# A change to a kernel

A Trainium2 kernel in Tile. Each change is traced through the code before it is run; then its result is given, and at the end why.

## The inputs

From the reference program:

~~~python
D_MODEL = 1024
BATCH = 1
SEQ = 512
DEPTH = 2
DEC_BATCH = 8
DEC_SEQ = 1
PAST_LEN = 2048
PAGE_SIZE = 128
N_A_LAYERS = DEPTH // 2
N_B_LAYERS = DEPTH - N_A_LAYERS
HEAD_DIM = 64
N_HEADS = D_MODEL // HEAD_DIM
N_KV_HEADS = 4
GROUP = N_HEADS // N_KV_HEADS
ROT_DIM = HEAD_DIM // 4
ROPE_THETA = 500000.0
WINDOW = 128
BLOCK = 128
CONV_WIDTH = 3
FFN_HIDDEN = -(-8 * D_MODEL // (3 * 256)) * 256
PLE_DIM = 256
RMS_EPS = 1e-6
NEG_INF = -1e30
kernel_name = "yoco_shortconv_swa_sink_decoder_step"
_drawn_inputs = setup_inputs
def setup_inputs(seed: int = 0) -> dict:
    key = jax.random.key(seed)
    ks = iter(jax.random.split(key, 40))
    f32 = jnp.float32
    def nrm(shape, scale):
        return jax.random.normal(next(ks), shape, f32) * scale
    w_buf = min(WINDOW, PAST_LEN)
    qw = N_HEADS * HEAD_DIM
    kvw = N_KV_HEADS * HEAD_DIM
    return {
        "x_prompt": nrm((BATCH, SEQ, D_MODEL), 1.0),
        "x_sample": nrm((DEC_BATCH, DEC_SEQ, D_MODEL), 1.0),
        "state_conv": nrm((N_A_LAYERS, DEC_BATCH, CONV_WIDTH - 1, D_MODEL), 1.0),
        "cache_k_win": nrm((DEC_BATCH, w_buf, N_KV_HEADS, HEAD_DIM), 1.0),
        "cache_v_win": nrm((DEC_BATCH, w_buf, N_KV_HEADS, HEAD_DIM), 1.0),
        "p_prompt": nrm((DEPTH, BATCH, SEQ, PLE_DIM), 1.0),
        "p_sample": nrm((DEPTH, DEC_BATCH, DEC_SEQ, PLE_DIM), 1.0),
        "norm_mix_g": 1.0 + nrm((DEPTH, D_MODEL), 0.02),
        "norm_ffn_g": 1.0 + nrm((DEPTH, D_MODEL), 0.02),
        "norm_ple_g": 1.0 + nrm((DEPTH, D_MODEL), 0.02),
        "kv_norm_g": 1.0 + nrm((D_MODEL,), 0.02),
        "final_norm_g": 1.0 + nrm((D_MODEL,), 0.02),
        "conv_w_in": nrm((N_A_LAYERS, D_MODEL, 3 * D_MODEL), D_MODEL ** -0.5),
        "conv_w": nrm((N_A_LAYERS, CONV_WIDTH, D_MODEL), CONV_WIDTH ** -0.5),
        "conv_w_out": nrm((N_A_LAYERS, D_MODEL, D_MODEL), D_MODEL ** -0.5),
        "w_k": nrm((D_MODEL, kvw), D_MODEL ** -0.5),
        "w_v": nrm((D_MODEL, kvw), D_MODEL ** -0.5),
        "w_q": nrm((N_B_LAYERS, D_MODEL, qw), D_MODEL ** -0.5),
        "sinks": nrm((N_B_LAYERS, N_HEADS), 0.5),
        "w_o": nrm((N_B_LAYERS, qw, D_MODEL), qw ** -0.5),
        "ffn_w_gate": nrm((DEPTH, D_MODEL, FFN_HIDDEN), D_MODEL ** -0.5),
        "ffn_w_up": nrm((DEPTH, D_MODEL, FFN_HIDDEN), D_MODEL ** -0.5),
        "ffn_w_down": nrm((DEPTH, FFN_HIDDEN, D_MODEL), FFN_HIDDEN ** -0.5),
        "ple_w_proj": nrm((DEPTH, PLE_DIM, D_MODEL), PLE_DIM ** -0.5),
        "ple_w_gate": nrm((DEPTH, D_MODEL, D_MODEL), D_MODEL ** -0.5),
    }
def setup_inputs(seed=0):
    import zlib
    import numpy as np
    out = dict(_drawn_inputs(seed))
    spreads = {}
    factors = {'norm_ffn_g': 3.933,
     'norm_ple_g': 64.0,
     'kv_norm_g': 8.374,
     'final_norm_g': 7.779,
     'sinks': 24.807}
    for name, (base, spread) in spreads.items():
        noise = np.random.default_rng([zlib.crc32(name.encode()), seed]).standard_normal(out[name].shape)
        drawn = base * np.exp(spread * noise) if base else spread * noise
        out[name] = __import__('jax').numpy.asarray(drawn.astype(out[name].dtype))
    for name, factor in factors.items():
        out[name] = (out[name] * factor).astype(out[name].dtype)
    return out
~~~

## The kernel

This version passes the check below. Lines that stand in the diff are not repeated here, as marked.

~~~python
from contextlib import ExitStack
import numpy as np
import concourse.bacc as bacc
import concourse.bass as bass
import concourse.tile as tile
from concourse import mybir
from concourse.bass_utils import run_bass_kernel_spmd
# ... lines 8 to 13 stand in the diff
D = 1024
S = 512
NB = 8
T = S + NB
TH = T // 2
KD = D // 128
FF = 2816
MF = FF // 128
PLE = 256
KP = PLE // 128
HD = 64
NH = 16
NKV = 4
GR = NH // NKV
WIN = 128
PAST = 2048
ROT = 16
# ... lines 31 to 36 stand in the diff
        cp = ctx.enter_context(tc.tile_pool(name="const", bufs=1))
        ap = ctx.enter_context(tc.tile_pool(name="acts", bufs=1))
        tp = ctx.enter_context(tc.tile_pool(name="temps", bufs=6))
        sp = ctx.enter_context(tc.tile_pool(name="small", bufs=4))
        wr = ctx.enter_context(tc.tile_pool(name="wraw", bufs=3))
        wp = ctx.enter_context(tc.tile_pool(name="wpair", bufs=4))
        pp = ctx.enter_context(tc.tile_pool(name="ps2", bufs=1, space=bass.MemoryType.PSUM))
        pq = ctx.enter_context(tc.tile_pool(name="ps1", bufs=1, space=bass.MemoryType.PSUM))
# ... lines 45 to 51 stand in the diff
        banks = {"tags": "ABC", "i": 0}
        def ps2(name):
            tags = banks["tags"]
            banks["i"] += 1
            return pp.tile([128, 2, 512], F32, tag=tags[banks["i"] % len(tags)], name=name)
        def ps1(name, shape=None):
# ... lines 58 to 74 stand in the diff
        DTAGS = ["E2", "E3", "E4", "E5", "E0", "E1"] + [f"D{i}" for i in range(3, 11)]
        def dpairs(n, first, name):
            out, i = [], first
            while len(out) < n:
                tag = DTAGS[i]
                i += 1
                w = 1 if tag[0] == "E" else 2
                t = slot(tag, [128, w, 2, T], F32R, f"{name}{tag}")
                out += [(t[:, q, 0, :], t[:, q, 1, :]) for q in range(w)]
            return out[:n]
        def split_to(pair, src):
            A.copy(pair[0], src)
            V.tensor_tensor(pair[1], src, pair[0].bitcast(F32), ALU.subtract)
        def prep(pair, n, k):
            A.mul(pair[0], h[k], gain(n, k))
            V.scalar_tensor_tensor(pair[1], h[k], gain(n, k), pair[0].bitcast(F32), ALU.mult, ALU.subtract)
        def wsplit(w, name, step=8, dst=None):
            kt = w.shape[1]
            res = []
            for k0 in range(0, kt, step):
                n = min(step, kt - k0)
                raw = wr.tile([128, 8, 128], F32, tag="raw", name=f"{name}r{k0}")
                nc.sync.dma_start(raw[:, :n], w[:, k0:k0 + n, :])
                for q0 in range(0, n, 4):
                    q = min(4, n - q0)
                    if dst is None:
                        pr = wp.tile([128, 2, 4, 128], F32R, tag="pair", name=f"{name}p{k0 + q0}")
                    else:
                        pr = dst[:, :, k0 + q0:k0 + q0 + q]
                    A.copy(pr[:, 0, :q], raw[:, q0:q0 + q])
                    V.tensor_tensor(pr[:, 1, :q], raw[:, q0:q0 + q], pr[:, 0, :q].bitcast(F32), ALU.subtract)
                    res += [(pr[:, 0, i, :], pr[:, 1, i, :]) for i in range(q)]
            return res
        def dense(w, xs, name, mid=None, ws=None):
            ps = ps2(name)
# ... lines 110 to 116 stand in the diff
                    for c in range(2):
                        TE.matmul(ps[:, c, :TH], l, r[:, c * TH:(c + 1) * TH],
                                  start=(k == 0 and i == 0), stop=(k == n - 1 and i == 2))
            return ps[:, :, :TH]
# ... lines 121 to 134 stand in the diff
                x, acc = h[k][:, self.cols], self.acc[:, :self.w]
                if self.n == 0:
                    A.activation(acc, x, AF.Square)
                else:
                    sq = temp(f"sq{self.name}{k}")[:, :self.w]
# ... lines 140 to 176 stand in the diff
        def after(m, norm, nids, pairs):
            norm.add(m)
# ... lines 179 to 191 stand in the diff
        convw = const("convw", [128, 3, KD])
        cstate = const("cstate", [128, KD, 2, NB])
        tabc = const("tabc", [128, T])
        tabs = const("tabs", [128, T])
# ... lines 196 to 216 stand in the diff
            V.scalar_tensor_tensor(c[:, 1:S], u[:, 0:S - 1], w[1], c[:, 1:S], ALU.mult, ALU.add)
            V.scalar_tensor_tensor(c[:, 2:S], u[:, 0:S - 2], w[0], c[:, 2:S], ALU.mult, ALU.add)
            V.scalar_tensor_tensor(c[:, S:], cstate[:, j, 1, :], w[1], c[:, S:], ALU.mult, ALU.add)
            V.scalar_tensor_tensor(c[:, S:], cstate[:, j, 0, :], w[0], c[:, S:], ALU.mult, ALU.add)
# ... lines 221 to 227 stand in the diff
            dp = slot("DP", [128, KP, 2, T], F32R, f"p{i}")
            pe = [(dp[:, q, 0, :], dp[:, q, 1, :]) for q in range(KP)]
            hid = dpairs(MF, 0, f"hid{i}")
            for m in range(MF):
                pg = dense(a["w_gate"][i, m], fx, f"g{i}{m}", nf.finish if m == 0 else None)
                t = temp(f"tg{i}{m}")
                V.tensor_tensor(halves(t), pg, halves(nf.r), ALU.mult)
                A.activation(t, t, AF.Silu)
                pu = dense(a["w_up"][i, m], fx, f"u{i}{m}")
                u = temp(f"tu{i}{m}")
                V.tensor_tensor(halves(u), pu, halves(nf.r), ALU.mult)
                V.tensor_tensor(u, t, u, ALU.mult)
                split_to(hid[m], u)
            for q in range(KP):
                pt = temp(f"pt{i}{q}")
                nc.sync.dma_start(pt, a["pT"][i, :, q, :])
                split_to(pe[q], pt)
            px = [xpair(k, f"px{i}{k}") for k in range(KD)]
            nq = Norm(f"q{i}")
            for m in range(KD):
                pd = dense(a["w_down"][i, m], hid, f"d{i}{m}")
                resid(m, pd, nq, ((N_PLE0, N_PLE1)[i],), (px,))
            return px, pe, nq
        fx = [xpair(k, f"fx0{k}") for k in range(KD)]
        nf = Norm("f0")
        for m in range(KD):
            po = dense(a["w_out"][m], yx, f"po{m}")
            resid(m, po, nf, (N_FFN0,), (fx,))
# ... lines 256 to 265 stand in the diff
            V.tensor_tensor(h[m], h[m], t, ALU.add)
            after(m, nk, (N_KV, N_MIX1), (kx, mx))
        dp = slot("DP", [128, 2, T], F32, "rope")
        cr, sr = dp[:, 0, :], dp[:, 1, :]
        shuf = list(range(8, 16)) + list(range(0, 8)) + list(range(16, 32))
        ksm = cp.tile([128, 2, NB], F32, tag="ksm", name="ksm")
        vsm = cp.tile([128, 2, NB], F32, tag="vsm", name="vsm")
        qsm = cp.tile([128, 8, NB], F32, tag="qsm", name="qsm")
# ... lines 274 to 293 stand in the diff
            pk = dense(a["w_k"][p], kx, f"k{p}", nk.finish if p == 0 else None)
            if p == 0:
                r = nk.r
                V.tensor_tensor(cr, tabc, r, ALU.mult)
                V.tensor_tensor(sr, tabs, r, ALU.mult)
            t = rope(pk, f"k{p}", cp.tile([128, T], F32, tag="k32", name="k32") if p else None)
            nc.sync.dma_start(o["kw"][:, p, :], t[:, S - WIN:])
            G.tensor_copy(ksm[:, p, :], t[:, S:])
            kt32.append(t)
        vt = []
        for p in range(2):
            pv = dense(a["w_v"][p], kx, f"v{p}")
            t = cp.tile([128, T], F32, tag="r2", name="vt1") if p else temp("vt0")
            V.tensor_tensor(halves(t), pv, halves(r), ALU.mult)
            nc.sync.dma_start(o["vw"][:, p, :], t[:, S - WIN:])
            G.tensor_copy(vsm[:, p, :], t[:, S:])
            vt.append(t)
# ... lines 311 to 317 stand in the diff
            V.tensor_tensor(vv[:, 1, :, 0::2, :], ps, vv[:, 0, :, 0::2, :].bitcast(F32), ALU.subtract)
            return vv.rearrange("p x n e d -> p x n (e d)")
        vv0 = vsplit(0, "D9")
        kk0 = ksplit(0, "D8", kt32[0])
        qx = [None] * 8
        def qtile(t_):
# ... lines 324 to 335 stand in the diff
            w = nk_ * 128
            nm_ = f"{p}{n}{e}"
            ps = pp.tile([128, 4, 256], F32, tag="C", name=f"s{nm_}")
            for j in range(4):
                for i in range(2):
                    TE.matmul(ps[:, j, :w], qx[4 * p + j][:, e, n * 128:(n + 1) * 128], kt[:, e, i, kc],
                              start=(i == 0), stop=(i == 1))
            P = slot(f"E{e}", [128, 4, 256], F32, f"P{nm_}")
            mxs = sp.tile([128, 4], F32, tag="mxs", name=f"mxs{nm_}")
            for j in range(4):
                V.tensor_tensor_reduce(P[:, j, :w], ps[:, j, :w], mask[:, 256 - w:], 1.0, -3e38,
                                       ALU.add, ALU.max, mxs[:, j:j + 1])
            sk = sinkb[:, 8 * p + 4 * e:8 * p + 4 * e + 4]
            V.tensor_tensor(mxs, mxs, sk, ALU.max)
            nmx = sp.tile([128, 4], F32, tag="nmx", name=f"nmx{nm_}")
            V.tensor_scalar(nmx, mxs, -1.0, None, ALU.mult)
            es = sp.tile([128, 4], F32, tag="es", name=f"es{nm_}")
            V.tensor_tensor(es, sk, mxs, ALU.subtract)
            A.activation(es, es, AF.Exp)
            sm = sp.tile([128, 4], F32, tag="sm", name=f"sm{nm_}")
            for j in range(4):
                A.activation(P[:, j, :w], P[:, j, :w], AF.Exp, bias=nmx[:, j:j + 1], accum_out=sm[:, j:j + 1])
# ... lines 358 to 364 stand in the diff
                for j in range(4):
                    TE.transpose(pt[:, j * 128:(j + 1) * 128], P[:, j, c * 128:(c + 1) * 128], ident)
                A.copy(PT[0][:, c], pt)
                V.tensor_tensor(PT[1][:, c], pt, PT[0][:, c].bitcast(F32), ALU.subtract)
            for c in range(nk_):
                b = n - nk_ + 1 + c
                for i, (x, y) in enumerate(((0, 0), (0, 1), (1, 0))):
                    TE.matmul(po, vv[:, x, b, e * HD:e * HD + 128], PT[y][:, c],
                              start=(e == 0 and c == 0 and i == 0), stop=(e == 1 and c == nk_ - 1 and i == 2))
        def attn(p, kt, vv, oh, ol):
            for n in range(4):
                po = pq.tile([128, 512], F32, tag="o", bufs=1, name=f"av{p}{n}")
                for e in range(2):
                    unit(p, n, e, kt, vv, po)
                po = po.rearrange("p (j c) -> p j c", j=4)
                c = slice(n * 128, (n + 1) * 128)
                A.copy(oh[:, :, c], po)
                V.tensor_tensor(ol[:, :, c], po, oh[:, :, c].bitcast(F32), ALU.subtract)
        def otiles(p, th, tl):
            return slot(th, [128, 4, T], F32R, f"oh{p}"), slot(tl, [128, 4, T], F32R, f"ol{p}")
        for t_ in range(4):
            qtile(t_)
        banks["tags"] = "AB"
        o0 = otiles(0, "D3", "D10")
        attn(0, kk0, vv0, *o0)
        for t_ in range(4, 8):
            qtile(t_)
        kk1 = ksplit(1, "D4", kt32[1])
        vv1 = vsplit(1, "D5")
        ks = slot("D6", [128, 2, NB, WIN + 2], F32, "ks")
        for p in range(2):
            nc.sync.dma_start(ks[:, p, :, :WIN], a["kc"][:, p, :, :])
            G.tensor_copy(ks[:, p, :, WIN], ksm[:, p, :])
        vc = slot("D7", [128, NB, 256], F32, "vc")
        nc.sync.dma_start(vc, a["vc"])
# ... lines 400 to 406 stand in the diff
            for j in range(4):
                for e in range(2):
                    rows = slice(e * HD, (e + 1) * HD)
                    c0 = 8 * p + 4 * e + j
                    G.tensor_copy(qe[rows, c0:c0 + 7 * 144 + 1:144], qsm[rows, 4 * p + j, :])
            for b in range(NB):
                TE.matmul(psx[:, :WIN + 1], qe[:, b * 128:(b + 1) * 128], ks[:, p, b, :WIN + 1],
                          start=(p == 0 and b == 0), stop=(p == 1 and b == NB - 1))
        mxs = sp.tile([128, 1], F32, tag="smx", name="smx")
        V.tensor_reduce(mxs, psx[:, :WIN + 1], AX.X, ALU.max)
        V.tensor_tensor(mxs, mxs, sinkr, ALU.max)
        nmx = sp.tile([128, 1], F32, tag="snm", name="snm")
        V.tensor_scalar(nmx, mxs, -1.0, None, ALU.mult)
        es = sp.tile([128, 1], F32, tag="ses", name="ses")
        A.activation(es, sinkr, AF.Exp, bias=nmx)
        sm = sp.tile([128, 1], F32, tag="ssm", name="ssm")
        P = slot("X2", [128, T], F32, "sP")
        A.activation(P[:, :WIN + 1], psx[:, :WIN + 1], AF.Exp, bias=nmx, accum_out=sm)
# ... lines 425 to 444 stand in the diff
                src = sov[rows, p, :, 4 * e:4 * e + 4].rearrange("p b j -> p j b")
                A.copy(oh[rows, :, S:], src)
                V.tensor_tensor(ol[rows, :, S:], src, oh[rows, :, S:].bitcast(F32), ALU.subtract)
        attn(1, kk1, vv1, *o1)
        for m in range(KD):
            po = dense(a["w_o"][m, :, 0:4], [(o0[0][:, j], o0[1][:, j]) for j in range(4)], f"o0{m}")
            V.tensor_tensor(halves(h[m]), halves(h[m]), po, ALU.add)
        fx = [xpair(k, f"fx1{k}") for k in range(KD)]
        nf = Norm("f1")
        for m in range(KD):
            po = dense(a["w_o"][m, :, 4:8], [(o1[0][:, j], o1[1][:, j]) for j in range(4)], f"o1{m}")
# ... lines 456 to 483 stand in the diff
                products(ps[:, 1, :TH], wj[m], pe, cols)
                V.tensor_tensor(t, ps[:, 1, :TH], t, ALU.mult)
# ... lines 486 to 494 stand in the diff
    "cs": (128, KD, 2 + 2 * NB),
    "kw": (128, 2, WIN + NB),
    "vw": (128, 2, WIN + NB),
    "kc": (128, 2, NB, WIN),
    "vc": (WIN - 1, NB, 256),
}
def _wtiles(w):
    kin, kout = w.shape[-2:]
    w = w.reshape(w.shape[:-2] + (kin // 128, 128, kout // 128, 128))
    n = w.ndim - 4
    return w.transpose(tuple(range(n)) + (n + 2, n + 1, n, n + 3))
def _fmajor(x):
    t, f = x.shape
    return x.reshape(t, f // 128, 128).transpose(2, 1, 0)
def _tables():
    half = ROT // 2
    inv = np.power(np.float64(THETA), -np.arange(half, dtype=np.float64) / half).astype(np.float32)
    pos = np.concatenate([np.arange(S), np.full(NB, PAST)]).astype(np.float32)
    ang = (pos[:, None] * inv[None, :]).astype(np.float64)
    cos, sin = np.cos(ang).astype(np.float32).T, np.sin(ang).astype(np.float32).T
    c = np.ones((128, T), np.float32)
    s = np.zeros((128, T), np.float32)
    for b in (0, HD):
        c[b:b + half], c[b + half:b + ROT] = cos, cos
        s[b:b + half], s[b + half:b + ROT] = -sin, sin
    q = np.arange(WIN)[:, None]
    k = np.arange(2 * WIN)[None, :]
    ok = (q + WIN - k >= 0) & (q + WIN - k <= WIN)
    return c, s, np.where(ok, 0.0, NEG).astype(np.float32)
def _layout(i):
    i = {k: np.asarray(v) for k, v in i.items()}
    r = {}
    r["xT"] = _fmajor(np.concatenate([i["x_prompt"][0], i["x_sample"][:, 0]], 0))
    r["pT"] = np.stack([_fmajor(np.concatenate([i["p_prompt"][l, 0], i["p_sample"][l, :, 0]], 0)) for l in range(2)])
    w_in = i["conv_w_in"][0].reshape(D, 3, KD, 128)[:, [1, 2, 0]]
    r["w_in"] = _wtiles(w_in.transpose(0, 2, 1, 3).reshape(D, 3 * D))
    r["w_out"] = _wtiles(i["conv_w_out"][0])
    r["w_gate"] = _wtiles(i["ffn_w_gate"])
    r["w_up"] = _wtiles(i["ffn_w_up"])
    r["w_down"] = _wtiles(i["ffn_w_down"])
    r["w_pgate"] = _wtiles(i["ple_w_gate"])
    r["w_proj"] = _wtiles(i["ple_w_proj"])
    r["w_k"] = _wtiles(i["w_k"])
    r["w_v"] = _wtiles(i["w_v"])
    wq = i["w_q"][0].reshape(D, 2, 2, GR, HD).transpose(0, 1, 3, 2, 4).reshape(D, D)
    r["w_q"] = _wtiles(wq)
    wo = i["w_o"][0].reshape(2, 2, GR, HD, D).transpose(0, 2, 1, 3, 4).reshape(D, D)
    r["w_o"] = _wtiles(wo)
    g = np.stack([i["norm_mix_g"][0], i["norm_ffn_g"][0], i["norm_ple_g"][0], i["kv_norm_g"],
                  i["norm_mix_g"][1], i["norm_ffn_g"][1], i["norm_ple_g"][1], i["final_norm_g"]])
    r["gains"] = g.reshape(8, KD, 128).transpose(2, 0, 1)
    r["convw"] = i["conv_w"][0].reshape(3, KD, 128).transpose(2, 0, 1)
    r["cstate"] = i["state_conv"][0].reshape(NB, 2, KD, 128).transpose(3, 2, 1, 0)
    r["kc"] = i["cache_k_win"].reshape(NB, WIN, 2, 128).transpose(3, 2, 0, 1)
    r["vc"] = i["cache_v_win"].reshape(NB, WIN, 256).transpose(1, 0, 2)
    r["sinkb"] = np.broadcast_to(i["sinks"][0], (128, NH))
    r["sinkr"] = np.tile(i["sinks"][0], NB).reshape(128, 1)
    r["ident"] = np.eye(128, dtype=np.float32)
    r["tabc"], r["tabs"], r["mask"] = _tables()
    return {k: np.ascontiguousarray(v) for k, v in r.items()}
def kernel(**inputs):
    arrays = _layout(inputs)
    nc = bacc.Bacc("TRN2", target_bir_lowering=False, num_devices=1)
    a = {k: nc.dram_tensor(f"in_{k}", v.shape, mybir.dt.from_np(v.dtype), kind="ExternalInput").ap()
         for k, v in arrays.items()}
    o = {k: nc.dram_tensor(f"out_{k}", s, F32, kind="ExternalOutput").ap() for k, s in _OUTS.items()}
    _program(nc, a, o)
    res = run_bass_kernel_spmd(nc, [{f"in_{k}": v for k, v in arrays.items()}], core_ids=[0]).results[0]
    res = {k: np.asarray(res[f"out_{k}"]) for k in _OUTS}
    y = res["y"].transpose(2, 1, 0).reshape(T, D)
    cs = res["cs"].transpose(2, 1, 0).reshape(2 + 2 * NB, D)
    kw = res["kw"].transpose(2, 1, 0).reshape(WIN + NB, NKV, HD)
    vw = res["vw"].transpose(2, 1, 0).reshape(WIN + NB, NKV, HD)
    ksw = res["kc"].transpose(2, 3, 1, 0).reshape(NB, WIN, NKV, HD)
    vsw = np.concatenate([res["vc"].transpose(1, 0, 2).reshape(NB, WIN - 1, NKV, HD), vw[WIN:][:, None]], 1)
    c = np.ascontiguousarray
    return (c(y[:S][None]), c(y[S:][:, None]), c(cs[:2][None, None]),
            c(np.stack([cs[2 + NB:], cs[2:2 + NB]], 1)[None]),
            c(kw[:WIN][None]), c(vw[:WIN][None]), c(ksw), c(vsw))
~~~

## The check

Each version is built for the chip and then run in the instruction-level simulator with its race detector on. The run must end, and the outputs must be finite and agree with the reference within bounds. A version can fail by a data race, a semaphore race, a deadlock, NaN or inf, wrong values, a read of memory that it has not written, or a refusal by the build. The simulator fills memory that was never written with NaN and refuses most reads of bytes that still belong to an earlier tile. Tile gives a tile its slot at its first write; tiles of one tag take their slots in the order in which the code first writes them, while other ready work may be reordered; a deadlock over slots is found when the kernel is built.

## Change 1, to the kernel above

~~~diff
--- before.py
+++ after.py
@@ -8,6 +8,7 @@
 F32 = mybir.dt.float32
 F32R = mybir.dt.float32r
 I32 = mybir.dt.int32
+BF16 = mybir.dt.bfloat16
 AF = mybir.ActivationFunctionType
 ALU = mybir.AluOpType
 AX = mybir.AxisListType
@@ -31,6 +32,7 @@
 THETA = 500000.0
 EPS = 1e-6
 NEG = -1e30
+WARM = 9
 N_MIX0, N_FFN0, N_PLE0, N_KV, N_MIX1, N_FFN1, N_PLE1, N_FIN = range(8)
 def _program(nc, a, o):
     with tile.TileContext(nc) as tc, ExitStack() as ctx:
@@ -45,7 +47,7 @@
         V, A, G, TE = nc.vector, nc.scalar, nc.gpsimd, nc.tensor
         def const(name, shape):
             t = cp.tile(shape, F32, tag=name, name=name)
-            G.dma_start(t, a[name])
+            nc.sync.dma_start(t, a[name])
             return t
         def temp(name, dt=F32, shape=None):
             return tp.tile(shape or [128, T], dt, tag="t", name=name)
@@ -58,17 +60,26 @@
             return pq.tile(shape or [128, 512], F32, tag="b", bufs=1, name=name)
         def halves(t):
             return t.rearrange("p (a c) -> p a c", a=2)
-        gains = const("gains", [128, 8, KD])
+        def slot(tag, shape, dt, name):
+            return ap.tile(shape, dt, tag=tag, name=name)
+        warm = sp.tile([128, 1], F32, tag="warm", bufs=1, name="warm")
+        G.memset(warm, 0.0)
+        A.copy(warm, warm)
+        zero = slot("E0", [128, 512], BF16, "zero")
+        G.memset(zero, 0.0)
+        pw = ps1("warmup")
+        for _ in range(WARM):
+            TE.matmul(pw, zero[:, :128], zero, start=True, stop=True)
         h = [cp.tile([128, T], F32, tag=f"h{k}", name=f"h{k}") for k in range(KD)]
         nc.sync.dma_start(h[0], a["xT"][:, 0, :])
-        ones = cp.tile([128, 1], F32, tag="ones", name="ones")
+        gains = cp.tile([128, 8, KD], F32, tag="gains", name="gains")
+        A.dma_start(gains, a["gains"])
+        ones = cp.tile([128, 128], F32, tag="ones", name="ones")
         G.memset(ones, 1.0 / D)
         g8 = cp.tile([128, KD], F32, tag="g8", name="g8")
         V.tensor_scalar(g8, gains[:, N_MIX1, :], HD ** -0.5, None, ALU.mult)
         def gain(n, k):
             return g8[:, k:k + 1] if n == N_MIX1 else gains[:, n, k:k + 1]
-        def slot(tag, shape, dt, name):
-            return ap.tile(shape, dt, tag=tag, name=name)
         def xpair(i, name):
             t = slot(f"X{i}", [128, 2, T], F32R, name)
             return t[:, 0, :], t[:, 1, :]
@@ -110,7 +121,7 @@
             ws = ws or wsplit(w, name)
             n = len(ws)
             for k in range(n):
-                if mid and k == 5:
+                if mid and k == 4:
                     mid()
                 (wh, wl), (xh, xl) = ws[k], xs[k]
                 for i, (l, r) in enumerate(((wh, xh), (wh, xl), (wl, xh))):
@@ -121,14 +132,14 @@
         def products(ps, ws, xs, cols, mid=None):
             n = len(ws)
             for k in range(n):
-                if mid and k == 5:
+                if mid and k == 4:
                     mid()
                 (wh, wl), (xh, xl) = ws[k], xs[k]
                 for i, (l, r) in enumerate(((wh, xh), (wh, xl), (wl, xh))):
                     TE.matmul(ps, l, r[:, cols], start=(k == 0 and i == 0), stop=(k == n - 1 and i == 2))
         class Norm:
-            def __init__(self, name, cols=slice(0, T), tag="r"):
-                self.name, self.cols, self.tag, self.n = name, cols, tag, 0
+            def __init__(self, name, cols=slice(0, T)):
+                self.name, self.cols, self.n = name, cols, 0
                 self.w = cols.stop - cols.start
                 self.acc = cp.tile([128, T], F32, tag="r2" if cols.start else "acc", name=f"acc{name}")
             def add(self, k):
@@ -140,37 +151,46 @@
                     A.activation(sq, x, AF.Square)
                     V.tensor_tensor(acc, acc, sq, ALU.add)
                 self.n += 1
-            def finish(self):
-                nm_, w = self.name, self.w
-                q = 104 if w == T else 52
-                nq = w // q
-                ms = ps1(f"ms{nm_}", [128, 16])
-                for c in range(nq):
-                    TE.matmul(ms[:q, c:c + 1], self.acc[:, c * q:(c + 1) * q], ones, start=True, stop=True)
-                x, yi, y, e = (sp.tile([128, 8], d, tag=f"n{i}", bufs=1, name=f"n{i}{nm_}")[:q, :nq]
-                               for i, d in enumerate((F32, I32, F32, F32)))
-                V.tensor_scalar(x, ms[:q, :nq], EPS, None, ALU.add)
+            def newton(self, x, yi, y, e):
                 V.tensor_scalar(yi, x.bitcast(I32), 1, None, ALU.logical_shift_right)
                 V.tensor_scalar(y.bitcast(I32), yi, -1.0, 1597463007.0, ALU.mult, ALU.add)
                 for _ in range(3):
                     V.scalar_tensor_tensor(e, y, -0.5, y, ALU.mult, ALU.mult)
                     V.tensor_tensor(e, e, x, ALU.mult)
                     V.scalar_tensor_tensor(y, e, 1.5, y, ALU.add, ALU.mult)
+            def finish(self, half=None):
+                nm_ = f"{self.name}{half}"
+                if not half:
+                    self.r = cp.tile([128, T], F32, tag="r", name=f"r{nm_}")
+                x, yi, e = temp(f"x{nm_}"), temp(f"yi{nm_}", I32), temp(f"e{nm_}")
+                halves_ = (0, 1) if half is None else (half,)
+                for c in halves_:
+                    cols = slice(c * TH, (c + 1) * TH)
+                    ms = pq.tile([128, 512], F32, tag="ob"[c], name=f"ms{nm_}{c}")[:, :TH]
+                    TE.matmul(ms, ones, self.acc[:, cols], start=True, stop=True)
+                    V.tensor_scalar(x[:, cols], ms, EPS, None, ALU.add)
+                cols = slice(halves_[0] * TH, (halves_[-1] + 1) * TH)
+                self.newton(x[:, cols], yi[:, cols], self.r[:, cols], e[:, cols])
+            def finish_short(self):
+                nm_, w = self.name, self.w
+                q, at = 88, (0, 86, 172)
+                nq = len(at)
+                ms = ps1(f"ms{nm_}", [128, 16])
+                for c, t0 in enumerate(at):
+                    TE.matmul(ms[:q, c:c + 1], self.acc[:, t0:t0 + q], ones[:, :1], start=True, stop=True)
+                x, yi, y, e = (sp.tile([128, 8], d, tag=f"n{i}", bufs=1, name=f"n{i}{nm_}")[:q, :nq]
+                               for i, d in enumerate((F32, I32, F32, F32)))
+                V.tensor_scalar(x, ms[:q, :nq], EPS, None, ALU.add)
+                self.newton(x, yi, y, e)
                 yr = sp.tile([128, 2, 8], F32R, tag="nr", bufs=1, name=f"nr{nm_}")
                 V.tensor_copy(yr[:q, 0, :nq], y)
                 V.tensor_tensor(yr[:q, 1, :nq], y, yr[:q, 0, :nq].bitcast(F32), ALU.subtract)
-                r = self.r = cp.tile([128, T], F32, tag=self.tag, name=f"r{nm_}")
-                n0 = min(nq, 4)
-                for lo, hi, tag in ((0, n0, "o"), (n0, nq, "b")):
-                    if lo == hi:
-                        continue
-                    ps = pq.tile([128, 512], F32, tag=tag, name=f"rb{nm_}{lo}")
-                    for c in range(lo, hi):
-                        for i in range(2):
-                            TE.matmul(ps[:, (c - lo) * q:(c - lo + 1) * q],
-                                      yr[:q, i, c:c + 1].broadcast_to([q, 128]), identr[:q, :q],
-                                      start=(i == 0), stop=(i == 1))
-                    A.copy(r[:, lo * q:hi * q], ps[:, :(hi - lo) * q])
+                ps = pq.tile([128, 512], F32, tag="o", name=f"rb{nm_}")
+                for c, t0 in enumerate(at):
+                    for i in range(2):
+                        TE.matmul(ps[:, t0:t0 + q], yr[:q, i, c:c + 1].broadcast_to([q, 128]), identr[:q, :q],
+                                  start=(i == 0), stop=(i == 1))
+                self.r = ps[:, :w]
         def resid(m, ps, norm, nid, pair):
             V.tensor_tensor(halves(h[m]), halves(h[m]), ps, ALU.add)
             after(m, norm, nid, pair)
@@ -179,13 +199,22 @@
             for nid, pr in zip(nids, pairs):
                 prep(pr[m], nid, m)
         cx = [xpair(k, f"cx{k}") for k in range(KD)]
-        nm = Norm("c")
+        w00 = wsplit(a["w_in"][0], "w00", 4)
         prep(cx[0], N_MIX0, 0)
-        w00 = wsplit(a["w_in"][0], "w00", 4)
         for k in range(1, KD):
             nc.sync.dma_start(h[k], a["xT"][:, k, :])
         for k in range(1, KD):
             prep(cx[k], N_MIX0, k)
+        w01 = wsplit(a["w_in"][1], "w01")
+        nm = Norm("c")
+        sq = [temp(f"sqg{q}") for q in range(2)]
+        for q in range(5):
+            A.activation(sq[min(q, 1)], h[q], AF.Square)
+            if q:
+                G.tensor_tensor(sq[0], sq[0], sq[1], ALU.add)
+        for k in range(5, KD):
+            nm.add(k)
+        V.tensor_tensor(nm.acc, nm.acc, sq[0], ALU.add)
         ident = const("ident", [128, 128])
         identr = cp.tile([128, 128], F32R, tag="identr", name="identr")
         A.copy(identr, ident)
@@ -196,21 +225,24 @@
         mask = const("mask", [128, 2 * WIN])
         sinkb = const("sinkb", [128, NH])
         sinkr = const("sinkr", [128, 1])
-        for k in range(KD):
-            nm.add(k)
         cs = cp.tile([128, KD, 2 + 2 * NB], F32, tag="cs", name="cs")
         G.tensor_copy(cs[:, :, 2 + NB:], cstate[:, :, 1, :])
         yx = dpairs(KD, 0, "y")
         for j in range(KD):
             pc = dense(a["w_in"][3 * j], cx, f"pc{j}", ws=w00 if j == 0 else None)
-            px_ = dense(a["w_in"][3 * j + 1], cx, f"px{j}", nm.finish if j == 0 else None)
+            px_ = dense(a["w_in"][3 * j + 1], cx, f"px{j}", nm.finish if j == 0 else None, w01 if j == 0 else None)
             if j == 0:
                 r = nm.r
                 r2 = cp.tile([128, T], F32, tag="r2", name="r2")
                 V.tensor_tensor(r2, r, r, ALU.mult)
             u = temp(f"u{j}")
-            V.tensor_tensor(halves(u), px_, halves(r2), ALU.mult)
-            V.tensor_tensor(halves(u), pc, halves(u), ALU.mult)
+            if j == 0:
+                A.copy(halves(u), pc)
+                V.tensor_tensor(halves(u), px_, halves(u), ALU.mult)
+                V.tensor_tensor(u, u, r2, ALU.mult)
+            else:
+                V.tensor_tensor(halves(u), px_, halves(r2), ALU.mult)
+                V.tensor_tensor(halves(u), pc, halves(u), ALU.mult)
             w = [convw[:, q, j:j + 1] for q in range(3)]
             c = temp(f"c{j}")
             A.mul(c, u, w[2])
@@ -221,7 +253,12 @@
             G.tensor_copy(cs[:, j, :2 + NB], u[:, S - 2:])
             V.tensor_tensor(c, c, r, ALU.mult)
             pb = dense(a["w_in"][3 * j + 2], cx, f"pb{j}")
-            V.tensor_tensor(halves(c), pb, halves(c), ALU.mult)
+            if j == 0:
+                b0 = temp("b0")
+                A.copy(halves(b0), pb)
+                V.tensor_tensor(c, b0, c, ALU.mult)
+            else:
+                V.tensor_tensor(halves(c), pb, halves(c), ALU.mult)
             split_to(yx[j], c)
         nc.sync.dma_start(o["cs"], cs)
         def ffn(i, fx, nf):
@@ -256,10 +293,15 @@
         px, pe, nq = ffn(0, fx, nf)
         kx, mx = dpairs(KD, 0, "kx"), dpairs(KD, 7, "mx")
         nk = Norm("k")
-        for m in range(KD):
-            pg = dense(a["w_pgate"][0, m], px, f"pg0{m}", nq.finish if m == 0 else None)
+        pg = {}
+        for i in range(KD + 2):
+            if i < KD:
+                pg[i] = dense(a["w_pgate"][0, i], px, f"pg0{i}", nq.finish if i == 0 else None)
+            m = i - 2
+            if m < 0:
+                continue
             t = temp(f"tq0{m}")
-            V.tensor_tensor(halves(t), pg, halves(nq.r), ALU.mult)
+            V.tensor_tensor(halves(t), pg[m], halves(nq.r), ALU.mult)
             A.activation(t, t, AF.Sigmoid)
             pj = dense(a["w_proj"][0, m], pe, f"pj0{m}")
             V.tensor_tensor(halves(t), pj, halves(t), ALU.mult)
@@ -274,20 +316,23 @@
         def rope(ps, name, t=None):
             q = temp(f"{name}a")
             V.stream_shuffle(halves(q), ps, shuf)
-            V.tensor_tensor(q, q, sr, ALU.mult)
+            G.tensor_tensor(q, q, sr, ALU.mult)
             t = temp(f"{name}b") if t is None else t
             V.tensor_tensor(halves(t), ps, halves(cr), ALU.mult)
-            V.tensor_tensor(t, t, q, ALU.add)
+            G.tensor_tensor(t, t, q, ALU.add)
             return t
-        def dup(dst, src, e):
-            nc.sync.dma_start(dst[(1 - e) * HD:(2 - e) * HD].bitcast(F32), src[e * HD:(e + 1) * HD].bitcast(F32))
+        def move(dst, d, src, e):
+            nc.sync.dma_start(dst[d * HD:(d + 1) * HD].bitcast(F32), src[e * HD:(e + 1) * HD].bitcast(F32))
+        def stage(t, name):
+            x = tuple(temp(f"{name}{i}", F32R) for i in "hl")
+            split_to(x, t)
+            return x
         def ksplit(p, tag, t):
             kt = slot(tag, [128, 2, 2, T], F32R, f"kk{p}")
-            for e in range(2):
-                rows = slice(e * HD, (e + 1) * HD)
-                A.copy(kt[rows, e, 0], t[rows])
-                V.tensor_tensor(kt[rows, e, 1], t[rows], kt[rows, e, 0].bitcast(F32), ALU.subtract)
-                dup(kt[:, e], kt[:, e], e)
+            for i, x in enumerate(stage(t, f"ks{p}")):
+                for e in range(2):
+                    for d in range(2):
+                        move(kt[:, e, i], d, x, e)
             return kt
         kt32 = []
         for p in range(2):
@@ -311,7 +356,7 @@
         def vsplit(p, tag):
             vv = slot(tag, [128, 2, 4, 3, HD], F32R, f"vv{p}")
             G.memset(vv[:, :, :, 1, :].bitcast(F32), 0.0)
-            ps = ps1(f"vps{p}", [128, 4, 2, HD])
+            ps = ps2(f"vps{p}")[:, 0].rearrange("p (n e d) -> p n e d", n=4, e=2)
             for n in range(4):
                 TE.transpose(ps[:, n].rearrange("p e d -> p (e d)"), vt[p][:, n * 128:(n + 1) * 128], ident)
             A.copy(vv[:, 0, :, 0::2, :], ps)
@@ -324,12 +369,10 @@
             qx[t_] = q2 = slot(f"X{t_}", [128, 2, T], F32R, f"q{t_}")
             t = rope(dense(a["w_q"][t_], mx, f"q{t_}"), f"q{t_}")
             G.tensor_copy(qsm[:, t_, :], t[:, S:])
-            lo = temp(f"qlo{t_}", F32R)
+            hi, lo = stage(t, f"qs{t_}")
             for e in range(2):
-                rows = slice(e * HD, (e + 1) * HD)
-                A.copy(q2[rows, e], t[rows])
-                V.tensor_tensor(lo[rows], t[rows], q2[rows, e].bitcast(F32), ALU.subtract)
-                dup(q2[:, e], lo, e)
+                move(q2[:, e], e, hi, e)
+                move(q2[:, e], 1 - e, lo, e)
         def unit(p, n, e, kt, vv, po):
             nk_ = 1 if n == 0 else 2
             kc = slice(max(n - 1, 0) * 128, (n + 1) * 128)
@@ -358,7 +401,12 @@
             V.tensor_tensor(sm, sm, es, ALU.add)
             V.reciprocal(sm, sm)
             for j in range(4):
-                V.tensor_scalar(P[:, j, :w], P[:, j, :w], sm[:, j:j + 1], None, ALU.mult)
+                if j in (1, 2):
+                    A.mul(P[:, j, :w], P[:, j, :w], sm[:, j:j + 1])
+                elif j == 3:
+                    G.tensor_scalar(P[:, j, :w], P[:, j, :w], sm[:, j:j + 1], 1.0, ALU.mult, ALU.mult)
+                else:
+                    V.tensor_scalar(P[:, j, :w], P[:, j, :w], sm[:, j:j + 1], None, ALU.mult)
             PT = [slot(f"E{2 + 2 * e + i}", [128, 2, 512], F32R, f"PT{nm_}{i}") for i in range(2)]
             for c in range(nk_):
                 pt = ps1(f"pt{nm_}{c}")
@@ -400,7 +448,8 @@
         nc.sync.dma_start(o["kc"], ks[:, :, :, 1:WIN + 1])
         nc.sync.dma_start(o["vc"], vc[1:])
         o1 = otiles(1, "D8", "D9")
-        psx = ps1("psx")
+        pse = ps2("pse")
+        psx, pst = pse[:, 0], pse[:, 1]
         for p in range(2):
             qe = slot(f"X{p}", [128, NB * 128], F32, f"qe{p}")
             G.memset(qe, 0.0)
@@ -425,20 +474,28 @@
         V.tensor_tensor(sm, sm, es, ALU.add)
         V.reciprocal(sm, sm)
         V.tensor_scalar(P[:, :WIN + 1], P[:, :WIN + 1], sm, None, ALU.mult)
-        pst = ps1("pst")
         TE.transpose(pst[:, :128], P[:, :128], ident)
         TE.matmul(pst[:, 128:256], P[:, WIN:WIN + 1].broadcast_to([128, 128]), ident, start=True, stop=True)
-        pts = slot("X3", [128, 2, T], F32, "sPT")[:, 0, :]
-        V.tensor_copy(pts[:, :256], pst[:, :256])
-        pso = ps1("pso", [128, 2, NB, 8])
-        sov = cp.tile([128, 2, NB, 8], F32, tag="so", name="so")
+        pt8 = slot("X3", [128, NB, 128], F32, "pt8")
+        G.memset(pt8, 0.0)
+        diag = pt8.rearrange("p b c -> p (b c)")[:, :NB * 144 - 128].rearrange("p (b c) -> p b c", c=16)[:, ::9]
+        V.tensor_copy(diag, pst[:, :128].rearrange("p (b c) -> p b c", b=NB))
+        pnew = cp.tile([128, 128], F32, tag="pnew", name="pnew")
+        V.tensor_copy(pnew, pst[:, 128:256])
+        pso = pse[:, 0, 256:512]
+        for b in range(NB):
+            TE.matmul(pso, pt8[:, b], vc[:, b], start=(b == 0), stop=(b == NB - 1))
+        so = sp.tile([128, 256], F32, tag="so", bufs=1, name="so")
+        V.tensor_copy(so, pso)
+        pot = pse[:, 1, 256:512].rearrange("p (g c) -> p g c", g=2)
         for p in range(2):
-            for b in range(NB):
-                TE.matmul(pso[:, p, b, :], vc[:, b, p * 128:(p + 1) * 128],
-                          pts[:, b * 16 + 8 * p:b * 16 + 8 * p + 8], start=True, stop=True)
-            nw = pts[:, 128:256].rearrange("p (b c) -> p b c", b=NB)[:, :, 8 * p:8 * p + 8]
-            V.tensor_tensor(sov[:, p], nw, vsm[:, p, :].unsqueeze(2).broadcast_to([128, NB, 8]), ALU.mult)
-        V.tensor_tensor(sov, sov, pso, ALU.add)
+            TE.transpose(pot[:, p], so[:, p * 128:(p + 1) * 128], ident)
+        sov = cp.tile([128, 2, NB, 8], F32, tag="sov", name="sov")
+        for p in range(2):
+            hs = slice(8 * p, 8 * p + 8)
+            V.tensor_tensor(sov[:, p], pnew.rearrange("p (b c) -> p b c", b=NB)[:, :, hs],
+                            vsm[:, p, :].unsqueeze(2).broadcast_to([128, NB, 8]), ALU.mult)
+            V.tensor_tensor(sov[:, p], sov[:, p], pot[:, p].rearrange("p (b c) -> p b c", b=NB)[:, :, hs], ALU.add)
         for p, (oh, ol) in enumerate((o0, o1)):
             for e in range(2):
                 rows = slice(e * HD, (e + 1) * HD)
@@ -456,28 +513,36 @@
             resid(m, po, nf, (N_FFN1,), (fx,))
         banks["tags"] = "ABC"
         px, pe, nq = ffn(1, fx, nf)
-        wj = []
-        for m in range(0, KD, 2):
-            t = slot(DTAGS[m // 2], [128, 2, 2, KP, 128], F32R, f"wj{m}")
-            for q in range(2):
-                wsplit(a["w_proj"][1, m + q], f"wj{m + q}", dst=t[:, q])
-                wj.append([(t[:, q, 0, k], t[:, q, 1, k]) for k in range(KP)])
-        wg = [wsplit(a["w_pgate"][1, m], f"wg{m}") for m in range(2)]
-        for m in range(2, KD):
-            t = slot(f"D{1 + m}", [128, 2, KD, 128], F32R, f"wg{m}")
-            wg.append([(t[:, 0, k], t[:, 1, k]) for k in range(KD)])
-            wsplit(a["w_pgate"][1, m], f"wg{m}", dst=t)
+        wj, wg = [], []
+        def load_last(m):
+            if m % 2 == 0:
+                t = slot(DTAGS[m // 2], [128, 2, 2, KP, 128], F32R, f"wj{m}")
+                for q in range(2):
+                    wsplit(a["w_proj"][1, m + q], f"wj{m + q}", dst=t[:, q])
+                    wj.append([(t[:, q, 0, k], t[:, q, 1, k]) for k in range(KP)])
+            if m < 2:
+                wg.append(wsplit(a["w_pgate"][1, m], f"wg{m}"))
+            else:
+                t = slot(f"D{1 + m}", [128, 2, KD, 128], F32R, f"wg{m}")
+                wg.append([(t[:, 0, k], t[:, 1, k]) for k in range(KD)])
+                wsplit(a["w_pgate"][1, m], f"wg{m}", dst=t)
         def out_y(ny):
-            for k in range(KD):
-                t = temp(f"y{k}{ny.name}")[:, :TH]
-                V.scalar_tensor_tensor(t, h[k][:, ny.cols], gain(N_FIN, k), ny.r[:, :TH], ALU.mult, ALU.mult)
-                nc.sync.dma_start(o["y"][:, k, ny.cols], t)
+            for k in range(0, KD, 2):
+                t = temp(f"y{k}{ny.name}", shape=[128, 2, TH])
+                for q in range(2):
+                    V.scalar_tensor_tensor(t[:, q], h[k + q][:, ny.cols], gain(N_FIN, k + q), ny.r, ALU.mult, ALU.mult)
+                nc.sync.dma_start(o["y"][:, k:k + 2, ny.cols], t)
         def last(c, mid):
             cols = slice(c * TH, (c + 1) * TH)
-            ny = Norm(f"y{c}", cols, "k32")
+            ny = Norm(f"y{c}", cols)
             for m in range(KD):
+                if c == 0:
+                    if m == 0:
+                        load_last(0)
+                    if m + 1 < KD:
+                        load_last(m + 1)
                 ps = ps2(f"pg1{m}{c}")
-                products(ps[:, 0, :TH], wg[m], px, cols, mid if m == 0 else None)
+                products(ps[:, 0, :TH], wg[m], px, cols, mid.get(m))
                 t = temp(f"tq1{m}{c}")[:, :TH]
                 V.tensor_tensor(t, ps[:, 0, :TH], nq.r[:, cols], ALU.mult)
                 A.activation(t, t, AF.Sigmoid)
@@ -486,9 +551,9 @@
                 V.tensor_tensor(h[m][:, cols], h[m][:, cols], t, ALU.add)
                 ny.add(m)
             return ny
-        ny0 = last(0, nq.finish)
-        ny1 = last(1, lambda: (ny0.finish(), out_y(ny0)))
-        ny1.finish()
+        ny0 = last(0, {0: lambda: nq.finish(0), 3: lambda: nq.finish(1)})
+        ny1 = last(1, {1: lambda: (ny0.finish_short(), out_y(ny0))})
+        ny1.finish_short()
         out_y(ny1)
 _OUTS = {
     "y": (128, KD, T),
~~~

### Trace

1. The hunks in order.
 - BF16 and `WARM = 9` are added. `const` moves to the sync queue.
 - `slot` moves up. `warm`, `zero` (tag E0, 1 KiB) and nine matmuls into PSUM tag "b" are added. `gains` goes to the ACT queue, and `ones` becomes [128,128].
 - `mid` fires at k == 4. `finish` is rewritten with [128,T] temps x, yi, e and PSUM tags "o"/"b". `finish_short` leaves its result in PSUM tag "o".
 - Prologue: w01 is split early, and the squares of h[0..4] are summed on GpSimd. Conv j == 0 is reordered.
 - The w_pgate loop of layer 0 runs two trips ahead, with `pg` a dict.
 - `rope`, `ksplit`, `qtile`: GpSimd ops and staged temps moved by DMA. `vsplit` uses `ps2`.
 - `unit`: normalisation is shared over three engines.
 - Decode: `pse` (two banks), `pt8` in X3, `pnew`, `so`, `sov`.
 - Tail: `load_last`, paired `out_y`, `nq.finish(0)` and `finish(1)`, `ny0.finish_short` at m = 1.

2. Warm-up: does anything read `zero` or `warm` unwritten? `G.memset(zero, 0.0)` and `G.memset(warm, 0.0)` precede both reads. The output is 512 fp32 columns, exactly one bank, and nothing reads `pw`. Nothing to follow.

3. `finish`: `TE.matmul(ms, ones, self.acc[:, cols], ...)` with `ones` = 1/D in 128×128 gives the mean on every partition, 260 columns in one bank. With half = 0 only columns 0:260 of x, yi, e and r are written and read; with half = 1, 260:520. `if not half` creates r for None and 0 only, so half 1 writes into the same r. Consistent.

4. `finish_short`: the starts are 0, 86, 172 with q = 88, and 172 + 88 = 260. Columns 86, 87, 172 and 173 are written twice. The second group starts with start=True, which overwrites, and holds the same token's value. Its start clears the bank's bits, but the earlier group has already had both its matmuls, so no sum is lost; the Trainium skill's PSUM page says only bits, not data, are cleared. `out_y` then has one PSUM input, `ny.r`, which VectorE may take.

5. Prologue sums: q = 0 writes sq[0]; q = 1..4 write sq[1], each added to sq[0]. Then `nm.add(5)` writes acc, 6 and 7 add, and sq[0] is added. All eight tiles are counted once. w00 takes two pair tiles and w01 two, out of four; pc0 then frees w00's. No jam.

6. Conv j == 0: u = pc, then px·u, then u·r2, the same product. b0 is a copy of pb, multiplied by c. Values hold.

7. The w_pgate loop. With `banks["tags"]` = "ABC", successive `ps2` calls rotate over three tags, called X, Y, Z here from pg0. By hand:
 - i=0: pg0→X. i=1: pg1→Y.
 - i=2: pg2→Z; m=0 reads pg0 into tq0_0; pj0→X.
 - i=3: pg3→Y; m=1 reads pg1 into tq0_1; pj1→Z.
 - i=4: pg4→X; m=2 reads pg2 into tq0_2; pj2→Y.
 Each tag has bufs=1. So pg3 is written in Y before the code's read of pg1, and pj1 is written in Z before the code's read of pg2.

8. Can reordering rescue these? For pg3: the read of pg1, `V.tensor_tensor(halves(t), pg[m], halves(nq.r), ALU.mult)`, needs only pg1, r and a temp slot, and none of these depends on pg3. VectorE may go first, so that one closes.

9. For pj1: it needs pg2 released, hence tq0_2 written. tq0_2 has tag "t". What first writes of "t" precede it in the code? After m=1's pj1 comes `V.tensor_tensor(h[m], h[m], t, ALU.add)` and `after(m, nk, ...)`, whose `norm.add(m)` with n = 1 takes `sq = temp(f"sq{self.name}{k}")` and runs `A.activation(sq, x, AF.Square)` on h[1]. So the order in tag "t" is tq0_0, tq0_1, sqk1, tq0_2. For m=0, n is 0 and acc is written directly, so no sq appears there.

10. Follow the circle. pj1's first matmul waits for pg2's release from Z. That release waits for the VectorE read of pg2 that first writes tq0_2. As first writes of one tag keep the code's order, tq0_2 comes after sqk1. sqk1 is the square of h[1] after its addition, which needs t = pj1·t, hence pj1. Six slots in "t" do not help, since the order, not the count, holds tq0_2 back. The circle contains no timing, so it holds on every schedule that keeps that order.

11. Tail, for the same kind of circle. `ny0` has cols.start 0, so its acc has tag "acc", like `nq.acc`, and `ny.add(0)` at m=0 writes it before `nq.finish(1)` reads `nq.acc` at m=3. The finish matmul needs only ones, `nq.acc` and bank "b". The products of m=1..3 need ps banks freed by reads that do not touch ny0's acc. sq1 and sq2 hold two temps while x, yi and e need three, which with a tq fits six. This one is escapable.

12. Attention: `stage` writes both temps in full, and four or two `move` DMAs cover all halves of kt and q2. In q2 the hi half goes to rows e and the lo half to 1 − e, as before. `G.tensor_scalar` touches only SBUF P; `rope`'s GpSimd ops read q and t in SBUF, never ps.

13. Decode: diag picks every ninth 16-wide row of 64, flat offset 144k = 128k + 16k, so block b holds its own 16 heads. pso sums the eight blocks to [128,256], in columns 256:512 of the bank whose psx was read earlier. Transposes give [128,128] for each p. The indices agree.

14. Weighing: values and operands trace clean. The ny0 acc overlap is escapable. The pj1/pg2/sqk1 circle in the two-ahead w_pgate loop is not escapable under the tag's first-write order, and it would be met while the kernel is built. The forecast is a deadlock; the remaining doubt is whether the slot order is kept as strictly as stated.

Verdict before the run: it deadlocks (chance of passing: 25 in 100).

### Result

The version deadlocked.

~~~text
DeadlockException: Deadlock detected!
Tile pj01_6538 (needed by I-6544, InstMatmult from kernel.py::129) is waiting for a slot of tag 'A' of pool 'ps2' (bufs=1); all of that tag's slots are held by pg02_6393.
Tile pj02_6625 (needed by I-6631, InstMatmult from kernel.py::129) is waiting for a slot of tag 'C' of pool 'ps2' (bufs=1); all of that tag's slots are held by pg03_6478.
Tile pj03p0_6715 (needed by I-6716, InstTensorCopy from kernel.py::115) is waiting for a slot of tag 'pair' of pool 'wpair' (bufs=4); all of that tag's slots are held by pg05p0_6655, pg05p4_6658, pj01p0_6541, pj02p0_6628.
Tile pg07r0_6827 (needed by I-6828, InstDMACopy from kernel.py::108) is waiting for a slot of tag 'raw' of pool 'wraw' (bufs=3); all of that tag's slots are held by pg06r0_6740, pj03r0_6713, pj04r0_6800.
If the tiles on a line above must be live at the same time, raise bufs= for their tag or give some of them another tag.
  line 626, in kernel: _program(nc, a, o)
  line 38, in _program: with tile.TileContext(nc) as tc, ExitStack() as ctx:
~~~

## Trying a fix

Steps 7 to 10 found it: pj01 waits for tag 'A' held by pg02, and pj02 for 'C' held by pg03. The 'pair' and 'raw' lines are work queued behind. Pinning banks keeps the two-trip lead: pj of a trip must follow its own pg.

~~~diff
--- before.py
+++ after.py
@@ -297,4 +297,5 @@
         for i in range(KD + 2):
             if i < KD:
+                banks["i"] = i
                 pg[i] = dense(a["w_pgate"][0, i], px, f"pg0{i}", nq.finish if i == 0 else None)
             m = i - 2
@@ -304,4 +305,5 @@
             V.tensor_tensor(halves(t), pg[m], halves(nq.r), ALU.mult)
             A.activation(t, t, AF.Sigmoid)
+            banks["i"] = m
             pj = dense(a["w_proj"][0, m], pe, f"pj0{m}")
             V.tensor_tensor(halves(t), pj, halves(t), ALU.mult)
~~~

Now pj m takes the tag of pg m, read just before it in code, and pg m+3 takes that tag after pj m is read. Every wait in the loop points to earlier code, with three tags and no new space. Later rotation starts at another tag, but printed readers precede each reuse. What remains is a fault that the build had not reached, such as the early write of the acc of ny0, which looks escapable. Chance of passing: 84 in 100.

The patched version passed the check.

The pass confirms that the loop's circle is gone with the two-trip lead kept; the chip was not tried. It also shows that the build escapes the early acc write of ny0. The patch cures the fault for the check and gives up only the free rotation of tags in that loop. It adds no space. The two inserted lines were tested together, so neither is proven alone. No other place to mend shows.

## Why change 1 failed

The rule, from the check's text, is that tiles of one tag are first written in code order. A product that takes the bank of a tile whose read stands later in the code is therefore safe only if that read needs nothing that waits for the product. Before the change each product of that loop was read in the code before the next one was written, so no such read stood later.

On a chip. The build stops while the instructions are being ordered, so no program exists and nothing reaches a chip.

The trace in hindsight. Steps 7 to 10 decided it: the rotation, then the order of tag "t" that keeps pg2 unread. Tag "t" is not in the message; that link follows from the code and from the check's stated rule, which answers step 14's doubt about strict order.

Step 12 is false as worded: "four or two `move` DMAs cover all halves of kt and q2". `ksplit` issues 2 × 2 × 2 = 8 and `qtile` 4; four and two hold only per staged temp. The coverage claimed is right. The same step's "touches only SBUF P" leaves out that `G.tensor_scalar` also reads `sm`; that tile lies in SBUF too, so the operation still stays out of PSUM.

Step 11's "escapable" is borne out: the patched version keeps those lines and passed.

To carry over. When a loop is changed to run products ahead of their readers over rotating PSUM tags, list the tag of each product in code order. For each one whose slot's previous holder is read later in the code, check whether that read needs anything that waits for the new product: an operand, a slot or, as here, an earlier first write in the tag of its output tile.
